# A change to a kernel

A Trainium2 kernel in Tile. Each change is traced through the code before it is run; then its result is given, and at the end why.

## The inputs

From the reference program:

~~~python
D_MODEL = 1024
BATCH = 1
SEQ = 512
DEPTH = 1
POOL_WINDOWS = (2, 4, 8, 16)
POOL_GROUPS = 4
POOL_W = D_MODEL // 2
POOL_GC = POOL_W // POOL_GROUPS
HEAD_DIM = 64
B_HEADS = 8
B_W = B_HEADS * HEAD_DIM
IDX_HEADS = 8
IDX_DIM = 32
DSA_TOPK = 256
C_HEADS = 8
C_KV_GROUPS = 2
C_W = C_HEADS * HEAD_DIM
KVW = C_KV_GROUPS * HEAD_DIM
CMP_LEN = 32
CMP_STRIDE = 16
SLC_LEN = 64
SLC_N = 16
WIN = 512
FORCE_BONUS = 1e4
N_BRANCH = 3
QBLK = 128
LN_EPS = 1e-5
NEG = -1e30
ALPHA = (2 * DEPTH) ** 0.25
BETA = (8 * DEPTH) ** -0.25
IN_WIDTHS = (POOL_W, POOL_W,
             B_W, HEAD_DIM, HEAD_DIM, B_W,
             IDX_HEADS * IDX_DIM, IDX_DIM, IDX_HEADS,
             C_W, KVW, KVW, KVW, KVW, KVW, KVW,
             C_HEADS * 3, C_W,
             N_BRANCH * D_MODEL)
N_IN = sum(IN_WIDTHS)
kernel_name = "hybrid_pool_dsa_nsa_deepnorm"
_drawn_inputs = setup_inputs
def setup_inputs(seed: int = 0) -> dict:
    key = jax.random.key(seed)
    ks = jax.random.split(key, 19)
    nrm = lambda k, shape, s: jax.random.normal(k, shape, jnp.float32) * s
    L, D = DEPTH, D_MODEL
    return {
        "x": nrm(ks[0], (BATCH, SEQ, D), 1.0),
        "w_in": nrm(ks[1], (L, D, N_IN), D ** -0.5),
        "b_in": nrm(ks[2], (L, N_IN), 0.02),
        "pool_w": nrm(ks[3], (L, POOL_GROUPS, POOL_GC, POOL_GC), POOL_GC ** -0.5),
        "pool_b": nrm(ks[4], (L, POOL_GROUPS, POOL_GC), 0.02),
        "pool_scale": 1.0 + nrm(ks[5], (L, POOL_W), 0.02),
        "cmp_pos_k": nrm(ks[6], (L, CMP_LEN, HEAD_DIM), 0.1),
        "cmp_pos_v": nrm(ks[7], (L, CMP_LEN, HEAD_DIM), 0.1),
        "cmp_w1_k": nrm(ks[8], (L, CMP_LEN * HEAD_DIM, HEAD_DIM), (CMP_LEN * HEAD_DIM) ** -0.5),
        "cmp_w2_k": nrm(ks[9], (L, HEAD_DIM, HEAD_DIM), HEAD_DIM ** -0.5),
        "cmp_w1_v": nrm(ks[10], (L, CMP_LEN * HEAD_DIM, HEAD_DIM), (CMP_LEN * HEAD_DIM) ** -0.5),
        "cmp_w2_v": nrm(ks[11], (L, HEAD_DIM, HEAD_DIM), HEAD_DIM ** -0.5),
        "w_proj_a": nrm(ks[12], (L, POOL_W, D), POOL_W ** -0.5 * BETA),
        "w_proj_b": nrm(ks[13], (L, B_W, D), B_W ** -0.5 * BETA),
        "w_proj_c": nrm(ks[14], (L, C_W, D), C_W ** -0.5 * BETA),
        "w_o": nrm(ks[15], (L, D, D), D ** -0.5 * BETA),
        "ln_g": 1.0 + nrm(ks[16], (L, D), 0.02),
        "ln_b": nrm(ks[17], (L, D), 0.02),
    }
def setup_inputs(seed=0):
    import zlib
    import numpy as np
    out = dict(_drawn_inputs(seed))
    spreads = {}
    factors = {'b_in': 8.0,
     'pool_b': 8.0,
     'pool_scale': 8.0,
     'cmp_pos_k': 8.0,
     'cmp_pos_v': 8.0,
     'cmp_w1_k': 8.0,
     'cmp_w2_k': 8.0,
     'cmp_w1_v': 4.354,
     'cmp_w2_v': 4.023,
     'w_proj_b': 3.043,
     'w_proj_c': 2.923,
     'ln_g': 2.86,
     'ln_b': 2.874}
    for name, (base, spread) in spreads.items():
        noise = np.random.default_rng([zlib.crc32(name.encode()), seed]).standard_normal(out[name].shape)
        drawn = base * np.exp(spread * noise) if base else spread * noise
        out[name] = __import__('jax').numpy.asarray(drawn.astype(out[name].dtype))
    for name, factor in factors.items():
        out[name] = (out[name] * factor).astype(out[name].dtype)
    return out
~~~

## The kernel

This version passes the check below.

~~~python
from contextlib import ExitStack
import concourse.bass as bass
import concourse.tile as tile
from concourse import mybir
from concourse._compat import with_exitstack
F32 = mybir.dt.float32
F32R = mybir.dt.float32r
BF = mybir.dt.bfloat16
F16 = mybir.dt.float16
AF = mybir.ActivationFunctionType
OP = mybir.AluOpType
AX = mybir.AxisListType
PSUM = bass.MemoryType.PSUM
S = 512
D = 1024
NT = S // 128
KT = D // 128
NEG = -1e30
MARK = -3e38
PSC = 2.0 ** 14
ALPHA = 2.0 ** 0.25
NV = 352
I_IQ, I_KK, I_CQ, I_KC, I_VC, I_CZ, I_BQ, I_BZ, I_AX, I_AZ, I_G = (
    1, 3, 5, 9, 10, 11, 15, 19, 23, 27, 31)
NTILES = I_G + 24
@with_exitstack
def trunk(ctx, tc, a, out, dbg=None):
    nc = tc.nc
    dbg = dbg or (lambda *_: None)
    cp = ctx.enter_context(tc.tile_pool(name="cp", bufs=1))
    big = ctx.enter_context(tc.tile_pool(name="big", bufs=1))
    wp = ctx.enter_context(tc.tile_pool(name="wp", bufs=3))
    sp = ctx.enter_context(tc.tile_pool(name="sp", bufs=4))
    pd = ctx.enter_context(tc.tile_pool(name="pd", bufs=3, space=PSUM))
    pq = ctx.enter_context(tc.tile_pool(name="pq", bufs=3, space=PSUM))
    pv = ctx.enter_context(tc.tile_pool(name="pv", bufs=2, space=PSUM))
    NU, NB = 28, 7
    def U(name, dt=F32, shape=(128, 2, 512)):
        return big.tile(list(shape), dt, tag="U", name=name, bufs=NU)
    def B(name, dt=F32, shape=(128, 512)):
        return big.tile(list(shape), dt, tag="B", name=name, bufs=NB)
    def sm(name, n=8):
        return sp.tile([128, n], F32, tag="sm", name=name, bufs=24)
    def dps(name, shape=(128, 512)):
        return pd.tile(list(shape), F32, tag="pd", name=name)
    def qps(name, shape=(128, 512)):
        return pq.tile(list(shape), F32, tag="pq", name=name)
    def f(ap):
        return ap.bitcast(F32)
    def split(h, l, src):
        nc.scalar.activation(h, src, AF.Copy)
        nc.vector.tensor_sub(l, src, f(h))
    def mm3(ps, wh, wl, rh, rl, start, stop):
        nc.tensor.matmul(ps, wh, rh, start=start, stop=False)
        nc.tensor.matmul(ps, wh, rl, start=False, stop=False)
        nc.tensor.matmul(ps, wl, rh, start=False, stop=stop)
    def const(name):
        t = cp.tile(list(a[name].shape), F32, name=name)
        nc.sync.dma_start(t, a[name])
        return t
    def load_w(src, n, tag="w"):
        st = wp.tile([128, 1024], F32, tag="wst", name=f"{tag}_st")
        h = wp.tile([128, 1024], F32R, tag="wh", name=f"{tag}_h")
        l = wp.tile([128, 1024], F32R, tag="wl", name=f"{tag}_l")
        with tc.high_priority():
            nc.sync.dma_start(st[:, :n], src)
            split(h[:, :n], l[:, :n], st[:, :n])
        return h, l
    xh = [U(f"xh{i}", F32R) for i in range(4)]
    xl = [U(f"xl{i}", F32R) for i in range(4)]
    with tc.high_priority():
        for k in range(KT):
            st = B("xst")
            nc.sync.dma_start(st, a["xT"][:, k, :])
            split(xh[k // 2][:, k % 2, :], xl[k // 2][:, k % 2, :], st)
    def X(part, k, s0=0, s1=S):
        return (xh, xl)[part][k // 2][:, k % 2, s0:s1]
    bias = const("bias")
    bhalf = cp.tile([128, NTILES], F32, name="bhalf")
    nc.vector.tensor_scalar(bhalf, bias, 0.5, None, op0=OP.mult)
    cmask = const("cmask")
    def dense(i, m=128, s0=0):
        wh, wl = load_w(a["wt"][i], 1024, f"w{i}")
        ps = dps(f"d{i}")
        n = S - s0
        for k in range(KT):
            w = slice(k * 128, k * 128 + m)
            mm3(ps[:m, :n], wh[:, w], wl[:, w], X(0, k, s0), X(1, k, s0), k == 0, k == KT - 1)
        return ps[:, :n], bias[:, i:i + 1]
    def hi(dst, src, b):
        nc.scalar.activation(dst, src, AF.Identity, bias=b)
    def lo(dst, src, b, h):
        nc.vector.scalar_tensor_tensor(dst, src, b, f(h), op0=OP.add, op1=OP.subtract)
    LOW, UPP = slice(0, 64), slice(64, 128)
    def keystack(name, ps, b, r):
        o = LOW if r == UPP else UPP
        kk = U(name, F32R)
        hi(kk[r, 0], ps[r], b[r])
        hi(kk[o, 0], ps[r], b[r])
        lo(kk[r, 1], ps[r], b[r], kk[r, 0])
        lo(kk[o, 1], ps[r], b[r], kk[r, 0])
        return kk
    ps, b = dense(0, m=96)
    KI = cp.tile([128, 512], F32R, name="ki")
    hi(KI[64:96], ps[64:96], b[64:96])
    hi(KI[0:32], ps[64:96], b[64:96])
    lo(KI[32:64], ps[64:96], b[64:96], KI[64:96])
    lo(KI[96:128], ps[64:96], b[64:96], KI[64:96])
    KB = keystack("kb", ps, b, LOW)
    QI = []
    for i in range(2):
        ps, b = dense(I_IQ + i, s0=128)
        for hh in range(4):
            if hh % 2 == 0:
                q2 = U(f"qi{i}{hh}", F32R)
            q = q2[:, hh % 2, :384]
            r = [slice(32 * (hh ^ z), 32 * (hh ^ z) + 32) for z in range(4)]
            hi(q[r[0]], ps[r[0]], b[r[0]])
            hi(q[r[1]], ps[r[0]], b[r[0]])
            lo(q[r[2]], ps[r[0]], b[r[0]], q[r[0]])
            lo(q[r[3]], ps[r[0]], b[r[0]], q[r[0]])
            QI.append(q)
    bve = cp.tile([128, NV], F32, name="bve")
    nc.sync.dma_start(bve, bass.AP(tensor=a["bve"].tensor, offset=a["bve"].offset, ap=[[0, 128], [1, NV]]))
    wvh, wvl = [], []
    for c in range(4):
        st = U(f"wvst{c}", F32, (128, 2, NV))
        h = U(f"wvh{c}", F32R, (128, 2, NV))
        l = U(f"wvl{c}", F32R, (128, 2, NV))
        nc.sync.dma_start(st, a["wve"][:, 2 * c:2 * c + 2, :])
        split(h, l, st)
        wvh.append(h)
        wvl.append(l)
    V = [cp.tile([128, NT, 320], BF, name=f"v{p}") for p in range(3)]
    IW = cp.tile([128, NT, 8], F32, name="iw")
    GS = cp.tile([128, NT, 24], F32, name="gs")
    for t in range(NT):
        ps = dps(f"ve{t}")[:, :NV]
        for k in range(KT):
            mm3(ps, X(0, k, t * 128, t * 128 + 128), X(1, k, t * 128, t * 128 + 128),
                wvh[k // 2][:, k % 2, :], wvl[k // 2][:, k % 2, :], k == 0, k == KT - 1)
        v = B("v32")[:, :NV]
        nc.vector.tensor_add(v, ps, bve)
        r = B("vr")[:, :320]
        nc.scalar.activation(V[0][:, t, :], v[:, :320], AF.Copy)
        nc.vector.tensor_sub(r, v[:, :320], V[0][:, t, :])
        nc.scalar.activation(V[1][:, t, :], r, AF.Copy)
        nc.vector.tensor_sub(V[2][:, t, :], r, V[1][:, t, :])
        nc.vector.tensor_scalar(IW[:, t, :], v[:, 320:328], 8 ** -0.5 * 32 ** -0.5, None, op0=OP.mult)
        g = sm("g", 24)
        nc.scalar.activation(g, v[:, 328:352], AF.Tanh, scale=0.5)
        nc.vector.tensor_scalar(GS[:, t, :], g, 1.0, PSC * 0.5, op0=OP.add, op1=OP.mult)
    negm = {}
    for j in range(1, NT):
        n = (j + 1) * 128
        acc = cp.tile([128, n], F32, name=f"acc{j}")
        for h in range(8):
            ps = qps(f"is{j}{h}")[:, :n]
            nc.tensor.matmul(ps, QI[h][:, (j - 1) * 128:j * 128], KI[:, :n], start=True, stop=True)
            rel = B("rel")[:, :n]
            nc.scalar.activation(rel, ps, AF.Relu)
            if h == 0:
                nc.vector.tensor_scalar(acc, rel, IW[:, j, 0:1], None, op0=OP.mult)
            else:
                nc.vector.scalar_tensor_tensor(acc, rel, IW[:, j, h:h + 1], acc, op0=OP.mult, op1=OP.add)
        dg = acc[:, j * 128:n]
        nc.vector.tensor_add(dg, dg, cmask[:, 384:512])
        dbg(f"score{j}", acc)
        m8 = sm("m8")
        for _ in range(16):
            nc.vector.max(m8, acc)
            nc.vector.match_replace(acc, m8, acc, MARK)
        nc.vector.tensor_scalar(acc, acc, MARK, NEG, op0=OP.not_equal, op1=OP.mult)
        negm[j] = acc
        dbg(f"negm{j}", acc)
    def queries(i, name):
        ps, b = dense(i)
        q = U(name, F32R)
        for hh, r, o in ((0, LOW, UPP), (1, UPP, LOW)):
            hi(q[r, hh], ps[r], b[r])
            lo(q[o, hh], ps[r], b[r], q[r, hh])
        return q
    ident = const("ident")
    KCH = cp.tile([128, 2, 32], F32R, name="kch")
    KCL = cp.tile([128, 2, 32], F32R, name="kcl")
    VC = [cp.tile([128, 2, 4, 64], BF, name=f"vc{p}") for p in range(3)]
    def compress(i, nm, m):
        pos = const("pos" + nm)
        w1s = U("w1s", F32, (128, 16, 64))
        w1h = U("w1h", F32R, (128, 16, 64))
        w1l = U("w1l", F32R, (128, 16, 64))
        nc.sync.dma_start(w1s, a["w1" + nm])
        split(w1h, w1l, w1s)
        w2s = const("w2" + nm)
        w2h = cp.tile([64, m], F32R, name="w2h" + nm)
        w2l = cp.tile([64, m], F32R, name="w2l" + nm)
        split(w2h, w2l, w2s)
        ps, b = dense(i)
        bk = U("bk", F32, (128, 2, 31, 16))
        for g in range(2):
            r = (LOW, UPP)[g]
            for hf in range(2):
                nc.vector.scalar_tensor_tensor(
                    bk[64 * hf:64 * hf + 64, g],
                    ps[r, 16 * hf:16 * hf + 496].rearrange("p (n l) -> p n l", l=16), b[r],
                    pos[r, None, 16 * hf:16 * hf + 16].to_broadcast([64, 31, 16]),
                    op0=OP.add, op1=OP.add)
        bh = U("bkh", F32R, (128, 62, 16))
        bl = U("bkl", F32R, (128, 62, 16))
        split(bh, bl, bk.rearrange("p g n l -> p (g n) l"))
        ps = qps("cp" + nm)[:62, :64]
        for l in range(16):
            mm3(ps, bh[:, :, l], bl[:, :, l], w1h[:, l, :], w1l[:, l, :], l == 0, l == 15)
        hs = sp.tile([62, 64], F32, name="hs", bufs=1)
        th = sp.tile([62, 64], F32, name="th", bufs=1)
        h2 = sp.tile([62, 64], F32, name="h2", bufs=1)
        nc.vector.tensor_copy(hs, ps)
        nc.scalar.activation(th, hs, AF.Tanh, scale=0.5)
        nc.vector.scalar_tensor_tensor(h2, th, 1.0, hs, op0=OP.add, op1=OP.mult)
        pt = qps("cpt" + nm)
        nc.tensor.transpose(pt[:64, :62], h2, ident[:62, :62])
        z = sp.tile([64, 2, 4, 32], F32, name="hz", bufs=1)
        nc.vector.memset(z, 0.0)
        for g in range(2):
            nc.scalar.activation(z[:, g, :, :31], pt[:64, None, 31 * g:31 * g + 31].to_broadcast([64, 4, 31]),
                                 AF.Copy, scale=0.5)
        zh = sp.tile([64, 2, 4, 32], F32R, name="hth", bufs=1)
        zl = sp.tile([64, 2, 4, 32], F32R, name="htl", bufs=1)
        split(zh, zl, z)
        return zh, zl, w2h, w2l
    def compressed():
        HH, HL, w2h, w2l = compress(I_KC, "k", 128)
        ps = qps("kc")[:, :64].rearrange("p (g n) -> p g n", g=2)
        mm3(ps, w2h, w2l, HH[:, :, 0, :], HL[:, :, 0, :], True, True)
        split(KCH, KCL, ps)
        HH, HL, w2h, w2l = compress(I_VC, "v", 64)
        bmask = const("bmask")
        v32 = sp.tile([128, 2, 64], F32, name="vc32", bufs=1)
        for g in range(2):
            ps = qps("vc")[:, :64]
            mm3(ps, HH[:, g].rearrange("p r n -> p (r n)"), HL[:, g].rearrange("p r n -> p (r n)"),
                w2h, w2l, True, True)
            nc.vector.tensor_copy(v32[:, g], ps)
        dbg("vc32", v32)
        for p in range(3):
            v1 = sp.tile([128, 2, 64], BF, name="vc1", bufs=2)
            nc.vector.tensor_copy(v1, v32)
            if p < 2:
                nc.vector.tensor_sub(v32, v32, v1)
            for g in range(2):
                nc.vector.tensor_mul(VC[p][:, g], v1[:, g, None, :].to_broadcast([128, 4, 64]),
                                     bmask[:, :, None].to_broadcast([128, 4, 64]))
    def silu2(i, dst):
        ps, b = dense(i)
        nc.scalar.activation(dst, ps, AF.Tanh, scale=0.5, bias=bhalf[:, i:i + 1])
        nc.vector.tensor_scalar(dst, dst, 1.0, None, op0=OP.add)
        nc.vector.scalar_tensor_tensor(dst, ps, b, dst, op0=OP.add, op1=OP.mult)
    def gates(i, name):
        z = U(name)
        for e in range(2):
            silu2(i + e, z[:, e])
        return z
    PARTS = ((0, 0), (0, 1), (0, 2), (1, 0), (1, 1))
    def unit(acc, j, p0, npair, Q, K, mask, vcol, gate, start):
        n = (j + 1) * 128
        nk = j + 1
        nh = 2 * npair
        s = U("s", F32, (128, 1024))[:, :nh * n].rearrange("p (i n) -> p i n", n=n)
        mx = sm("mx", 4)
        den = sm("den", 4)
        for i in range(nh):
            ps = qps("qk")[:, :n]
            q = Q[p0 + i // 2][:, i % 2, j * 128:(j + 1) * 128]
            nc.tensor.matmul(ps, q, K[:, 0, :n], start=True, stop=False)
            nc.tensor.matmul(ps, q, K[:, 1, :n], start=False, stop=True)
            nc.vector.tensor_tensor_reduce(s[:, i], ps, mask, 1.0, -3e38, OP.add, OP.max, mx[:, i:i + 1])
        nb = sm("nb", 4)
        nc.vector.tensor_scalar(nb[:, :nh], mx[:, :nh], -0.125, None, op0=OP.mult)
        for i in range(nh):
            nc.scalar.activation(s[:, i], s[:, i], AF.Exp, scale=0.125, bias=nb[:, i:i + 1],
                                 accum_out=den[:, i:i + 1])
        r = sm("r", 4)
        nc.vector.reciprocal(r[:, :nh], den[:, :nh])
        if gate is None:
            nc.vector.tensor_scalar(r[:, :nh], r[:, :nh], PSC, None, op0=OP.mult)
        else:
            nc.vector.tensor_mul(r[:, :nh], r[:, :nh], gate)
        p = U("p", F16, (128, 2, 1024))
        for i in range(nh):
            c = slice(i * n, i * n + n)
            nc.scalar.activation(p[:, 0, c], s[:, i], AF.Copy, scale=r[:, i:i + 1])
            nc.vector.scalar_tensor_tensor(p[:, 1, c], s[:, i], r[:, i:i + 1], p[:, 0, c],
                                           op0=OP.mult, op1=OP.subtract)
        pt = U("pt", F16, (128, 2, 8, 128))
        for z in range(2):
            nc.sync.dma_start_transpose(pt[:, z, :nh * nk, :], p[:, z, :nh * n])
        pw = [pt[:, z, :nh * nk, :].rearrange("p (i k) t -> p i k t", k=nk) for z in range(2)]
        for k in range(nk):
            for z, vp in PARTS:
                for hf in range(2):
                    nc.tensor.matmul(acc[64 * hf:64 * hf + 64, p0:p0 + npair, :], V[vp][:, k, vcol:vcol + 64],
                                     pw[z][:, hf::2, k, :], start=start, stop=False, skip_group_check=True)
                start = False
    def units(acc, j, Q, K, mask, vcol, gate, start):
        if j < 2:
            unit(acc, j, 0, 2, Q, K, mask, vcol, gate, start)
        else:
            for p in range(2):
                unit(acc, j, p, 1, Q, K, mask, vcol, None if gate is None else gate[:, 2 * p:2 * p + 2],
                     start and p == 0)
    def cmp_probs(g, Q):
        ps = qps("sc").rearrange("p (j h n) -> p j h n", j=4, h=4)
        for j in range(NT):
            for h in range(4):
                q = Q[h // 2][:, h % 2, j * 128:(j + 1) * 128]
                nc.tensor.matmul(ps[:, j, h, :], q, KCH[:, g, :], start=True, stop=False)
                nc.tensor.matmul(ps[:, j, h, :], q, KCL[:, g, :], start=False, stop=True)
        s = sp.tile([128, 4, 4, 32], F32, name="cs", bufs=1)
        for j in range(NT):
            nc.vector.tensor_add(s[:, j], ps[:, j], mcmp[:, j, None, :].to_broadcast([128, 4, 32]))
        sv = s.rearrange("p j h n -> p (j h) n")
        mx = sm("cmx", 16)
        nc.vector.tensor_reduce(mx, sv, AX.X, OP.max)
        nc.vector.tensor_sub(sv, sv, mx[:, :, None].to_broadcast([128, 16, 32]))
        nc.scalar.activation(sv, sv, AF.Exp, scale=0.125)
        den = sm("cden", 16)
        nc.vector.tensor_reduce(den, sv, AX.X, OP.add)
        r = sm("cr", 16)
        nc.vector.reciprocal(r, den)
        rv = r.rearrange("p (j h) -> p j h", h=4)
        nc.vector.tensor_mul(rv, rv, GS[:, :, 12 * g:12 * g + 12:3])
        nc.vector.tensor_scalar(rv[:, 0], rv[:, 0], rowv, None, op0=OP.mult)
        nc.vector.tensor_mul(sv, sv, r[:, :, None].to_broadcast([128, 16, 32]))
        p = sp.tile([128, 2, 512], F16, name="cpp", bufs=1)
        s2 = s.rearrange("p j h n -> p (j h n)")
        nc.scalar.activation(p[:, 0], s2, AF.Copy)
        nc.vector.tensor_sub(p[:, 1], s2, p[:, 0])
        pt = sp.tile([128, 2, 4, 128], F16, name="cpt", bufs=1)
        for z in range(2):
            nc.sync.dma_start_transpose(pt[:, z], p[:, z])
        return pt
    def cmp_av(acc, j, g, pt):
        first = True
        for e in range(2):
            for z, vp in PARTS:
                nc.tensor.matmul(acc[:, e, :], VC[vp][:, g, 2 * e:2 * e + 2, :].rearrange("p a d -> p (a d)"),
                                 pt[:, z, j, :], start=first, stop=False, skip_group_check=True)
                first = False
    def finish(acc, j, Z, YH, YL):
        y = sp.tile([128, 2, 128], F32, name="y32", bufs=2)
        c = slice(j * 128, j * 128 + 128)
        nc.vector.scalar_tensor_tensor(y, acc, 0.5 / PSC, Z[:, :, c], op0=OP.mult, op1=OP.mult)
        nc.scalar.activation(YH[:, :, c], y, AF.Copy)
        nc.vector.tensor_sub(YL[:, :, c], y, f(YH[:, :, c]))
        return y
    def psum_acc(name):
        return pv.tile([128, 2, 128], F32, tag="pv", name=name)
    mcmp, rowv = const("mcmp"), const("rowv")
    YC, YB, YA = [], [], []
    for g in range(2):
        ps, b = dense(I_KK + g)
        K2 = [keystack(f"kk{g}{i}", ps, b, (LOW, UPP)[i]) for i in range(2)]
        Q = [queries(I_CQ + 2 * g + e, f"cq{g}{e}") for e in range(2)]
        if g == 0:
            compressed()
        Z = gates(I_CZ + 2 * g, f"zc{g}")
        YC.append((U(f"ych{g}", F32R), U(f"ycl{g}", F32R)))
        pt = cmp_probs(g, Q)
        for j in range(NT):
            acc = psum_acc(f"yc{g}{j}")
            cmp_av(acc, j, g, pt)
            gv = GS[:, j, :].rearrange("p (h b) -> p h b", b=3)
            for br in range(2):
                units(acc, j, Q, K2[br], cmask[:, (3 - j) * 128:], 64 + 128 * br + 64 * g,
                      gv[:, 4 * g:4 * g + 4, 1 + br], False)
            y = finish(acc, j, Z, *YC[g])
            dbg(f"yc{g}{j}", y)
    for g in range(2):
        Q = [queries(I_BQ + 2 * g + e, f"bq{g}{e}") for e in range(2)]
        Z = gates(I_BZ + 2 * g, f"zb{g}")
        YB.append((U(f"ybh{g}", F32R), U(f"ybl{g}", F32R)))
        for j in range(NT):
            acc = psum_acc(f"yb{g}{j}")
            units(acc, j, Q, KB, cmask[:, 384:] if j == 0 else negm[j], 0, None, True)
            y = finish(acc, j, Z, *YB[g])
            dbg(f"yb{g}{j}", y)
    plw = B("plw", F32, (128, 4, 128))
    nc.sync.dma_start(plw, a["pool_w"])
    plh = cp.tile([128, 4, 128], F32R, name="plh")
    pll = cp.tile([128, 4, 128], F32R, name="pll")
    split(plh, pll, plw)
    plb, pls, rcnt = const("pool_b"), const("pool_scale"), const("rcnt")
    for g in range(4):
        w = 2 << g
        ps, b = dense(I_AX + g)
        z = B("za")
        silu2(I_AZ + g, z)
        nc.gpsimd.tensor_scalar(z, z, pls[:, g:g + 1], 0.5, op0=OP.mult, op1=OP.mult)
        x0 = B("x0")
        nc.scalar.activation(x0, ps, AF.Identity, bias=b)
        cur = x0
        for i in range(g + 1):
            nxt = B("xs")
            sft = 1 << i
            nc.gpsimd.tensor_add(nxt[:, sft:], cur[:, sft:], cur[:, :S - sft])
            nc.gpsimd.tensor_copy(nxt[:, :sft], cur[:, :sft])
            cur = nxt
        po = B("po")
        nc.vector.scalar_tensor_tensor(po, cur, 1.0 / w, x0, op0=OP.mult, op1=OP.subtract)
        e = sm("pe", 16)
        nc.vector.tensor_mul(e[:, :w - 1], cur[:, :w - 1], rcnt[:, :w - 1])
        nc.vector.tensor_sub(po[:, :w - 1], e[:, :w - 1], x0[:, :w - 1])
        ph = U("phl", F32R)
        split(ph[:, 0], ph[:, 1], po)
        ps = dps("pool")
        mm3(ps, plh[:, g], pll[:, g], ph[:, 0], ph[:, 1], True, True)
        y = B("ya")
        nc.vector.scalar_tensor_tensor(y, ps, plb[:, g:g + 1], z, op0=OP.add, op1=OP.mult)
        if g % 2 == 0:
            YA.append((U(f"yah{g}", F32R), U(f"yal{g}", F32R)))
        split(YA[g // 2][0][:, g % 2], YA[g // 2][1][:, g % 2], y)
        dbg(f"ya{g}", y)
    Y = (YA, YB, YC)
    MH = [U(f"mh{i}", F32R) for i in range(4)]
    ML = [U(f"ml{i}", F32R) for i in range(4)]
    for d in range(KT):
        tg = []
        for br in range(3):
            i = I_G + 3 * d + br
            ps, b = dense(i)
            t = B("tg")
            nc.scalar.activation(t, ps, AF.Tanh, scale=0.5, bias=bhalf[:, i:i + 1])
            tg.append(t)
        for br in range(3):
            wh, wl = load_w(a["wp"][br, d], 512, f"wp{br}")
            ps = dps("pp")
            for e in range(4):
                w = slice(e * 128, e * 128 + 128)
                yh, yl = Y[br][e // 2]
                mm3(ps, wh[:, w], wl[:, w], yh[:, e % 2], yl[:, e % 2], e == 0, e == 3)
            nc.vector.scalar_tensor_tensor(tg[br], tg[br], 1.0, ps, op0=OP.add, op1=OP.mult)
            if br:
                nc.gpsimd.tensor_add(tg[0], tg[0], tg[br])
        split(MH[d // 2][:, d % 2], ML[d // 2][:, d % 2], tg[0])
        dbg(f"m{d}", tg[0])
    lng, lnb = U("lng", F32, (128, 1024)), U("lnb", F32, (128, 1024))
    for t_, nme in ((lng, "ln_g"), (lnb, "ln_b")):
        nc.sync.dma_start(t_, bass.AP(tensor=a[nme].tensor, offset=a[nme].offset, ap=[[0, 128], [1, D]]))
    Zt = [U(f"z{i}", F32, (128, 1024)) for i in range(NT)]
    for t in range(NT):
        nc.sync.dma_start(Zt[t], a["x"][t * 128:(t + 1) * 128, :])
        nc.gpsimd.tensor_scalar(Zt[t], Zt[t], ALPHA, 1.0, op0=OP.mult, op1=OP.mult)
    for hf in range(2):
        WO = []
        for c in range(4):
            h, l = U(f"woh{hf}{c}", F32R), U(f"wol{hf}{c}", F32R)
            st = wp.tile([128, 2, 512], F32, tag="wst", name="wo_st")
            nc.sync.dma_start(st, a["wo"][hf, c])
            split(h, l, st)
            WO.append((h, l))
        for t in range(NT):
            ps = dps("wo")
            c = slice(t * 128, (t + 1) * 128)
            for k in range(KT):
                wh, wl = WO[k // 2]
                mm3(ps, MH[k // 2][:, k % 2, c], ML[k // 2][:, k % 2, c], wh[:, k % 2], wl[:, k % 2],
                    k == 0, k == KT - 1)
            z = Zt[t][:, hf * 512:(hf + 1) * 512]
            nc.vector.scalar_tensor_tensor(z, ps, 0.5, z, op0=OP.mult, op1=OP.add)
            if hf == 0:
                continue
            z = Zt[t]
            st = sm("bst", 12)
            for q in range(2):
                nc.vector.bn_stats(st[:, 6 * q:6 * q + 6], z[:, 512 * q:512 * q + 512])
            mv = sm("mv", 2)
            nc.vector.bn_aggr(mv, st)
            ve = sm("ve", 1)
            nc.vector.tensor_scalar(ve, mv[:, 1:2], 1e-5, None, op0=OP.add)
            y = sm("rs", 1)
            nc.scalar.activation(y, ve, AF.Sqrt)
            nc.vector.reciprocal(y, y)
            e = sm("nw", 1)
            nc.vector.tensor_mul(e, y, y)
            nc.vector.tensor_mul(e, e, ve)
            nc.vector.tensor_scalar(e, e, -0.5, 1.5, op0=OP.mult, op1=OP.add)
            nc.vector.tensor_mul(y, y, e)
            nc.vector.tensor_scalar(z, z, mv[:, 0:1], y, op0=OP.subtract, op1=OP.mult)
            nc.vector.tensor_mul(z, z, lng)
            nc.vector.tensor_add(z, z, lnb)
            nc.sync.dma_start(out[t * 128:(t + 1) * 128, :], z)
def layout(v):
    import numpy as np
    v = {k: np.asarray(x) for k, x in v.items()}
    x, w, b = v["x"][0], v["w_in"][0], v["b_in"][0]
    names = ["a_x", "a_z", "b_q", "b_k", "b_v", "b_z", "i_q", "i_k", "i_w", "c_q", "c_kc", "c_vc", "c_ks",
             "c_vs", "c_kw", "c_vw", "c_g", "c_z", "g"]
    widths = [512, 512, 512, 64, 64, 512, 256, 32, 8, 512, 128, 128, 128, 128, 128, 128, 24, 512, 3072]
    col, o = {}, 0
    for n, wd in zip(names, widths):
        col[n] = np.arange(o, o + wd)
        o += wd
    tiles = [np.concatenate([col["b_k"], col["i_k"], col["i_k"]])]
    tiles += np.split(col["i_q"], 2)
    for g in range(2):
        tiles.append(np.concatenate([col[n][64 * g:64 * g + 64] for n in ("c_ks", "c_kw")]))
    for n in ("c_q", "c_kc", "c_vc", "c_z", "b_q", "b_z", "a_x", "a_z"):
        tiles += np.split(col[n], len(col[n]) // 128)
    for d in range(8):
        tiles += [col["g"][1024 * br + 128 * d:1024 * br + 128 * d + 128] for br in range(3)]
    ix = np.stack(tiles)
    vi = np.concatenate([col[n] for n in ("b_v", "c_vs", "c_vw", "i_w", "c_g")])
    c = np.ascontiguousarray
    r = {
        "x": x,
        "xT": c(x.T.reshape(8, 128, S).transpose(1, 0, 2)),
        "wt": c(w.reshape(8, 128, -1)[:, :, ix].transpose(2, 1, 0, 3).reshape(NTILES, 128, 1024)),
        "bias": c(b[ix].T),
        "wve": c(w[:, vi].reshape(8, 128, NV).transpose(1, 0, 2)),
        "bve": c(b[vi]),
        "wp": c(np.stack([v[n][0] for n in ("w_proj_a", "w_proj_b", "w_proj_c")])
                .reshape(3, 4, 128, 8, 128).transpose(0, 3, 2, 1, 4).reshape(3, 8, 128, 512)),
        "wo": c(v["w_o"][0].reshape(4, 2, 128, 2, 512).transpose(3, 0, 2, 1, 4).reshape(2, 4, 128, 1024)),
        "pool_w": c(v["pool_w"][0].transpose(1, 0, 2)),
        "pool_b": c(v["pool_b"][0].T),
        "pool_scale": c(v["pool_scale"][0].reshape(4, 128).T),
        "ln_g": v["ln_g"][0], "ln_b": v["ln_b"][0],
    }
    for n in "kv":
        p = v["cmp_pos_" + n][0].T
        r["pos" + n] = c(np.concatenate([p, p]))
        r["w1" + n] = c(v["cmp_w1_" + n][0].reshape(2, 16, 64, 64).transpose(0, 2, 1, 3).reshape(128, 16, 64))
    r["w2k"] = c(np.concatenate([v["cmp_w2_k"][0]] * 2, 1))
    r["w2v"] = c(v["cmp_w2_v"][0])
    f4 = np.float32
    t = np.arange(128)
    r["cmask"] = np.concatenate([np.zeros((128, 384), f4), np.where(t[None] <= t[:, None], 0, NEG).astype(f4)], 1)
    r["ident"] = np.eye(128, dtype=f4)
    n = np.arange(32)
    tt = (np.arange(4)[None, :] * 128 + t[:, None])[:, :, None]
    r["mcmp"] = np.where((16 * n + 31 <= tt) & (n < 31), 0, NEG).astype(f4)
    r["rowv"] = (t >= 31).astype(f4)[:, None]
    r["bmask"] = (t[:, None] // 32 == np.arange(4)[None]).astype(f4)
    r["rcnt"] = c(np.broadcast_to((1.0 / np.arange(1, 17)).astype(f4), (128, 16)))
    return {k: c(x) for k, x in r.items()}
def kernel(**inputs):
    import concourse.bacc as _bacc
    from concourse.bass_utils import run_bass_kernel_spmd as _run
    nc = _bacc.Bacc("TRN2", target_bir_lowering=False, num_devices=1)
    arrays, args = {}, {}
    for name, v in layout(inputs).items():
        arrays[f"in_{name}_dram"] = v
        args[name] = nc.dram_tensor(f"in_{name}_dram", v.shape, mybir.dt.from_np(v.dtype), kind="ExternalInput").ap()
    out = nc.dram_tensor("out_0_dram", (S, D), F32, kind="ExternalOutput").ap()
    with tile.TileContext(nc) as tc:
        trunk(tc, args, out)
    r = _run(nc, [arrays], core_ids=[0])
    return r.results[0]["out_0_dram"].reshape(1, S, D)
~~~

## The check

Each version is built for the chip and then run in the instruction-level simulator with its race detector on. The run must end, and the outputs must be finite and agree with the reference within bounds. A version can fail by a data race, a semaphore race, a deadlock, NaN or inf, wrong values, a read of memory that it has not written, or a refusal by the build. The simulator fills memory that was never written with NaN and refuses most reads of bytes that still belong to an earlier tile. Tile gives a tile its slot at its first write; tiles of one tag take their slots in the order in which the code first writes them, while other ready work may be reordered; a deadlock over slots is found when the kernel is built.

## Change 1, to the kernel above

~~~diff
--- before.py
+++ after.py
@@ -34,9 +34,11 @@
     pd = ctx.enter_context(tc.tile_pool(name="pd", bufs=3, space=PSUM))
     pq = ctx.enter_context(tc.tile_pool(name="pq", bufs=3, space=PSUM))
     pv = ctx.enter_context(tc.tile_pool(name="pv", bufs=2, space=PSUM))
-    NU, NB = 28, 7
+    NU, NT_, NB = 20, 12, 7
     def U(name, dt=F32, shape=(128, 2, 512)):
         return big.tile(list(shape), dt, tag="U", name=name, bufs=NU)
+    def T(name, dt=F32, shape=(128, 1024)):
+        return big.tile(list(shape), dt, tag="T", name=name, bufs=NT_)
     def B(name, dt=F32, shape=(128, 512)):
         return big.tile(list(shape), dt, tag="B", name=name, bufs=NB)
     def sm(name, n=8):
@@ -120,13 +122,13 @@
             lo(q[r[2]], ps[r[0]], b[r[0]], q[r[0]])
             lo(q[r[3]], ps[r[0]], b[r[0]], q[r[0]])
             QI.append(q)
-    bve = cp.tile([128, NV], F32, name="bve")
+    bve = B("bve", F32, (128, NV))
     nc.sync.dma_start(bve, bass.AP(tensor=a["bve"].tensor, offset=a["bve"].offset, ap=[[0, 128], [1, NV]]))
     wvh, wvl = [], []
     for c in range(4):
-        st = U(f"wvst{c}", F32, (128, 2, NV))
-        h = U(f"wvh{c}", F32R, (128, 2, NV))
-        l = U(f"wvl{c}", F32R, (128, 2, NV))
+        st = T(f"wvst{c}", F32, (128, 2, NV))
+        h = T(f"wvh{c}", F32R, (128, 2, NV))
+        l = T(f"wvl{c}", F32R, (128, 2, NV))
         nc.sync.dma_start(st, a["wve"][:, 2 * c:2 * c + 2, :])
         split(h, l, st)
         wvh.append(h)
@@ -166,13 +168,16 @@
         dg = acc[:, j * 128:n]
         nc.vector.tensor_add(dg, dg, cmask[:, 384:512])
         dbg(f"score{j}", acc)
-        m8 = sm("m8")
+        negm[j] = acc
+    def topk():
         for _ in range(16):
-            nc.vector.max(m8, acc)
-            nc.vector.match_replace(acc, m8, acc, MARK)
-        nc.vector.tensor_scalar(acc, acc, MARK, NEG, op0=OP.not_equal, op1=OP.mult)
-        negm[j] = acc
-        dbg(f"negm{j}", acc)
+            for j in (3, 2, 1):
+                m8 = sm("m8")
+                nc.vector.max(m8, negm[j])
+                nc.vector.match_replace(negm[j], m8, negm[j], MARK)
+        for j in (1, 2, 3):
+            nc.vector.tensor_scalar(negm[j], negm[j], MARK, NEG, op0=OP.not_equal, op1=OP.mult)
+            dbg(f"negm{j}", negm[j])
     def queries(i, name):
         ps, b = dense(i)
         q = U(name, F32R)
@@ -186,17 +191,16 @@
     VC = [cp.tile([128, 2, 4, 64], BF, name=f"vc{p}") for p in range(3)]
     def compress(i, nm, m):
         pos = const("pos" + nm)
-        w1s = U("w1s", F32, (128, 16, 64))
-        w1h = U("w1h", F32R, (128, 16, 64))
-        w1l = U("w1l", F32R, (128, 16, 64))
+        w1s = T("w1s", F32, (128, 16, 64))
+        w1h = T("w1h", F32R, (128, 16, 64))
+        w1l = T("w1l", F32R, (128, 16, 64))
         nc.sync.dma_start(w1s, a["w1" + nm])
         split(w1h, w1l, w1s)
-        w2s = const("w2" + nm)
-        w2h = cp.tile([64, m], F32R, name="w2h" + nm)
-        w2l = cp.tile([64, m], F32R, name="w2l" + nm)
+        w2s, w2h, w2l = B("w2s", F32, (64, m)), B("w2h", F32R, (64, m)), B("w2l", F32R, (64, m))
+        nc.sync.dma_start(w2s, a["w2" + nm])
         split(w2h, w2l, w2s)
         ps, b = dense(i)
-        bk = U("bk", F32, (128, 2, 31, 16))
+        bk = T("bk", F32, (128, 2, 31, 16))
         for g in range(2):
             r = (LOW, UPP)[g]
             for hf in range(2):
@@ -205,8 +209,8 @@
                     ps[r, 16 * hf:16 * hf + 496].rearrange("p (n l) -> p n l", l=16), b[r],
                     pos[r, None, 16 * hf:16 * hf + 16].to_broadcast([64, 31, 16]),
                     op0=OP.add, op1=OP.add)
-        bh = U("bkh", F32R, (128, 62, 16))
-        bl = U("bkl", F32R, (128, 62, 16))
+        bh = T("bkh", F32R, (128, 62, 16))
+        bl = T("bkl", F32R, (128, 62, 16))
         split(bh, bl, bk.rearrange("p g n l -> p (g n) l"))
         ps = qps("cp" + nm)[:62, :64]
         for l in range(16):
@@ -219,13 +223,13 @@
         nc.vector.scalar_tensor_tensor(h2, th, 1.0, hs, op0=OP.add, op1=OP.mult)
         pt = qps("cpt" + nm)
         nc.tensor.transpose(pt[:64, :62], h2, ident[:62, :62])
-        z = sp.tile([64, 2, 4, 32], F32, name="hz", bufs=1)
+        z = B("hz", F32, (64, 2, 4, 32))
         nc.vector.memset(z, 0.0)
         for g in range(2):
             nc.scalar.activation(z[:, g, :, :31], pt[:64, None, 31 * g:31 * g + 31].to_broadcast([64, 4, 31]),
                                  AF.Copy, scale=0.5)
-        zh = sp.tile([64, 2, 4, 32], F32R, name="hth", bufs=1)
-        zl = sp.tile([64, 2, 4, 32], F32R, name="htl", bufs=1)
+        zh = B("hth", F32R, (64, 2, 4, 32))
+        zl = B("htl", F32R, (64, 2, 4, 32))
         split(zh, zl, z)
         return zh, zl, w2h, w2l
     def compressed():
@@ -265,7 +269,7 @@
         n = (j + 1) * 128
         nk = j + 1
         nh = 2 * npair
-        s = U("s", F32, (128, 1024))[:, :nh * n].rearrange("p (i n) -> p i n", n=n)
+        s = T("s")[:, :nh * n].rearrange("p (i n) -> p i n", n=n)
         mx = sm("mx", 4)
         den = sm("den", 4)
         for i in range(nh):
@@ -285,13 +289,13 @@
             nc.vector.tensor_scalar(r[:, :nh], r[:, :nh], PSC, None, op0=OP.mult)
         else:
             nc.vector.tensor_mul(r[:, :nh], r[:, :nh], gate)
-        p = U("p", F16, (128, 2, 1024))
+        p = T("p", F16, (128, 2, 1024))
         for i in range(nh):
             c = slice(i * n, i * n + n)
             nc.scalar.activation(p[:, 0, c], s[:, i], AF.Copy, scale=r[:, i:i + 1])
             nc.vector.scalar_tensor_tensor(p[:, 1, c], s[:, i], r[:, i:i + 1], p[:, 0, c],
                                            op0=OP.mult, op1=OP.subtract)
-        pt = U("pt", F16, (128, 2, 8, 128))
+        pt = T("pt", F16, (128, 2, 8, 128))
         for z in range(2):
             nc.sync.dma_start_transpose(pt[:, z, :nh * nk, :], p[:, z, :nh * n])
         pw = [pt[:, z, :nh * nk, :].rearrange("p (i k) t -> p i k t", k=nk) for z in range(2)]
@@ -315,7 +319,7 @@
                 q = Q[h // 2][:, h % 2, j * 128:(j + 1) * 128]
                 nc.tensor.matmul(ps[:, j, h, :], q, KCH[:, g, :], start=True, stop=False)
                 nc.tensor.matmul(ps[:, j, h, :], q, KCL[:, g, :], start=False, stop=True)
-        s = sp.tile([128, 4, 4, 32], F32, name="cs", bufs=1)
+        s = T("cs", F32, (128, 4, 4, 32))
         for j in range(NT):
             nc.vector.tensor_add(s[:, j], ps[:, j], mcmp[:, j, None, :].to_broadcast([128, 4, 32]))
         sv = s.rearrange("p j h n -> p (j h) n")
@@ -331,11 +335,11 @@
         nc.vector.tensor_mul(rv, rv, GS[:, :, 12 * g:12 * g + 12:3])
         nc.vector.tensor_scalar(rv[:, 0], rv[:, 0], rowv, None, op0=OP.mult)
         nc.vector.tensor_mul(sv, sv, r[:, :, None].to_broadcast([128, 16, 32]))
-        p = sp.tile([128, 2, 512], F16, name="cpp", bufs=1)
+        p = T("cpp", F16, (128, 2, 512))
         s2 = s.rearrange("p j h n -> p (j h n)")
         nc.scalar.activation(p[:, 0], s2, AF.Copy)
         nc.vector.tensor_sub(p[:, 1], s2, p[:, 0])
-        pt = sp.tile([128, 2, 4, 128], F16, name="cpt", bufs=1)
+        pt = T("cpt", F16, (128, 2, 4, 128))
         for z in range(2):
             nc.sync.dma_start_transpose(pt[:, z], p[:, z])
         return pt
@@ -375,6 +379,8 @@
                       gv[:, 4 * g:4 * g + 4, 1 + br], False)
             y = finish(acc, j, Z, *YC[g])
             dbg(f"yc{g}{j}", y)
+        if g == 0:
+            topk()
     for g in range(2):
         Q = [queries(I_BQ + 2 * g + e, f"bq{g}{e}") for e in range(2)]
         Z = gates(I_BZ + 2 * g, f"zb{g}")
@@ -386,8 +392,8 @@
             dbg(f"yb{g}{j}", y)
     plw = B("plw", F32, (128, 4, 128))
     nc.sync.dma_start(plw, a["pool_w"])
-    plh = cp.tile([128, 4, 128], F32R, name="plh")
-    pll = cp.tile([128, 4, 128], F32R, name="pll")
+    plh = B("plh", F32R, (128, 4, 128))
+    pll = B("pll", F32R, (128, 4, 128))
     split(plh, pll, plw)
     plb, pls, rcnt = const("pool_b"), const("pool_scale"), const("rcnt")
     for g in range(4):
~~~

### Trace

**Step 1. The diff, hunk by hunk.**
- Pool sizes: tag U drops from 28 to 20 slots of 4 KiB. A new tag T has 12 slots of 4 KiB. B stays at 7 slots.
- `bve` moves from `cp` to B. `wvst`, `wvh`, `wvl` move from U to T.
- Index selection: the 16 rounds of `max` / `match_replace` leave the score loop and become `topk()`, interleaved over j = 3, 2, 1 with a fresh `m8` (tag sm) each time.
- `compress`: `w1s/w1h/w1l`, `bk`, `bkh`, `bkl` go from U to T. `w2s/w2h/w2l` and `hz/hth/htl` go to B.
- `unit`: `s`, `p`, `pt` go from U to T. `cmp_probs`: `cs`, `cpp`, `cpt` go from `sp` to T.
- The call `topk()` sits after the g = 0 trip of the C branch.
- `plh`, `pll` go from `cp` to B.

**Step 2. Space.** U and T together take 32 × 4096 = 131072 bytes per partition, against 28 × 4096 = 114688 before: 16384 more. Removed from `cp` are `bve` 1408, the two `w2` triples 1536 + 768, and `plh`/`pll` 4096. Removed from `sp` are 3 × 1024 and 3 × 2048. That is 17024 bytes, so the unpadded total shrinks by 640. Each new B tile is at most 2048 bytes and each new T tile at most 4096, so no slot grows. The space closes.

**Step 3. Does T have enough slots?** In the `wve` load the order is st, h, l per c. At c = 3 the six earlier h/l tiles are live, with st3, h3, l3 making 9 of 12. In `compress` at most `w1s/w1h/w1l/bk/bkh/bkl` are live, 6. In the branches `cpt` stays for four j trips beside `s`, `p`, `pt`, 4. All are at or below 12.

**Step 4. Does B have enough slots?** While V is built, `bve`, `v32` and `vr` are live: 3. In `compress`, `w2h`, `w2l`, `hz`, `hth`, `htl` are live: 5; the k set ends with the `kc` matmuls, before the v set begins. In the pool branch at g = 3, `plh`, `pll`, `za`, `x0`, `cur`, `nxt` make 6, and `po` with the last `cur` also gives 6. The merge loop holds three `tg` after `plh` and `pll` are finished. Seven suffices.

**Step 5. Is `negm[j]` finished before it is read?** The three `acc` tiles are separate `cp` tiles, fully written at h = 0 and masked on the diagonal. `topk()` stands in the code before the B branch, where `negm[j]` is first used as a mask. For each j every round reads the `negm[j]` that the previous round wrote, all through `nc.vector` on tiles, and Tile derives the waits from the tile accesses. Sixteen rounds of 8 remove 256 entries, as before. For j = 1 (256 columns) all entries become MARK, and `not_equal` then gives 0 everywhere. The masked future keys could matter there, but the order of operations within one j is unchanged, so the values match the earlier arithmetic. Each `m8` is one of 24 sm slots and lives for two instructions.

**Step 6. Does U have enough slots up to the B branch?** `xh` and `xl` are 4 + 4 tiles, and every `dense` reads them through `X`, up to the gates at `I_G`. Up to the scores there are 8 + `kb` 1 + four `qi` = 13. In the C branch, g = 0 holds 8 + 1 + `K2` 2 + `Q` 2 + `Z` 1 + `ych/ycl` 2 = 16. Trip g = 1 adds the older Y pair: 18. In the B branch, g = 0 holds 8 + `kb` 1 + YC 4 + `Q` 2 + `Z` 1 + YB 2 = 18. At g = 1, when `finish` first writes `ybh1` and `ybl1`, the sum is 8 + 1 + 4 + 2 + 1 + 4 = 20. This fits with nothing left.

**Step 7. The pool branch.** `kb`, `Q` and `Z` have now had their last reads. Live are 8 of `xh/xl`, YC 4 and YB 4: 16. At g = 0, `ph = U("phl", F32R)` makes 17; its readers end with the `pool` matmuls, and then `yah0`, `yal0` bring the total to 18.
- g = 1: `phl` makes 19, and is released.
- g = 2: `phl` makes 19, is released, and `split(YA[g // 2][0]..., YA[g // 2][1]...)` first writes `yah2` and `yal2`: 20.
- g = 3: `split(ph[:, 0], ph[:, 1], po)` needs a slot for the fourth `phl`, the 21st tile.

Can any of the 20 be released before that write?
- `xh/xl`: no. `dense(I_G + 3 * d + br)` still reads them, later in the code.
- YC, YB and YA0: no. `yh, yl = Y[br][e // 2]` reads all of them in the merge loop.
- `yah2/yal2`: no. Their half `g % 2 == 1` is written in this very trip, from `y`, which needs the `pool` matmul, which needs `phl`.

That closes a cycle: `phl` waits for a slot, and the releases wait for work that depends on `phl`.

**Step 8. Could reordering avoid it?** Tiles of tag U are first written in code order, so `yah2/yal2` precede the last `phl`, and the merge cannot finish without YA. Freeing `xh/xl` early would mean running all 24 gate projections first. Their 24 results sit in `tg` tiles of B, which has 7 slots, and each d's `tg` group must combine with the projected Y before it is freed. Independently, the merge loop writes `MH` and `ML`, still from U. At d = 0 the split needs two slots beyond 8 + 12 = 20, with `xh/xl` needed for d = 1 and Y needed through d = 7. At d = 6 the need is 8 + 12 + 8 = 28, exactly the old `NU`.

**Step 9. Remaining places.** `cmp_probs` writes all of `cs` before reading it, and its `cpp` planes are both written before the transposes. `hz` is zeroed by `memset` before the partial activation. `w2h` is written over all `m` columns by `split`. Nothing here reads unwritten bytes, and partition ranges and dtypes keep their earlier form.

**Step 10. Weighing.** The moved tiles are sound in T and B, and the moved selection stays ordered before its reader. What was not reduced is the set of long-lived U tiles: 20 slots face a requirement of 21 in the pool branch and 28 in the merge. This is certain on every schedule that respects the write order, and is met while the slots are assigned. The forecast is a deadlock over tag U, found by the build, with `phl` at g = 3 the first tile without a slot in code order.

Verdict before the run: it deadlocks (chance of passing: 3 in 100).

### Result

The version deadlocked.

~~~text
DeadlockException: Deadlock detected!
Tile wp0_h_4533 (needed by I-4536, InstActivation from kernel.py::53) is waiting for a slot of tag 'wh' of pool 'wp' (bufs=3); all of that tag's slots are held by w31_h_4434, w32_h_4467, w33_h_4500.
Tile w34_st_4596 (needed by I-4599, InstDMACopy from kernel.py::68) is waiting for a slot of tag 'wst' of pool 'wp' (bufs=3); all of that tag's slots are held by wp0_st_4532, wp1_st_4552, wp2_st_4573.
Tile phl_4414 (needed by I-4415, InstActivation from kernel.py::53) is waiting for a slot of tag 'U' of pool 'big' (bufs=20); all of that tag's slots are held by xh0_76, xh1_77, xh2_78, xh3_79, xl0_80, xl1_81, xl2_82, xl3_83, yah0_4137, yah2_4324, yal0_4138, yal2_4325, ybh0_3146, ybh1_3663, ybl0_3147, ybl1_3664, ych0_1026, ych1_2180, ycl0_1027, ycl1_2181.
If the tiles on a line above must be live at the same time, raise bufs= for their tag or give some of them another tag.
  line 561, in kernel: with tile.TileContext(nc) as tc:
~~~

## Trying a fix

Step 7 found this fault: `phl_4414` waits for tag `U`, whose 20 slots hold the listed `xh`, `xl`, `yah`, `yal`, `ybh`, `ybl`, `ych` and `ycl` tiles. Step 8 adds `MH` and `ML`. A repair can house `phl` and those eight in idle `T`, within the same space.

~~~diff
--- before.py
+++ after.py
@@ -417,5 +417,5 @@
         nc.vector.tensor_mul(e[:, :w - 1], cur[:, :w - 1], rcnt[:, :w - 1])
         nc.vector.tensor_sub(po[:, :w - 1], e[:, :w - 1], x0[:, :w - 1])
-        ph = U("phl", F32R)
+        ph = T("phl", F32R, (128, 2, 512))
         split(ph[:, 0], ph[:, 1], po)
         ps = dps("pool")
@@ -428,6 +428,6 @@
         dbg(f"ya{g}", y)
     Y = (YA, YB, YC)
-    MH = [U(f"mh{i}", F32R) for i in range(4)]
-    ML = [U(f"ml{i}", F32R) for i in range(4)]
+    MH = [T(f"mh{i}", F32R, (128, 2, 512)) for i in range(4)]
+    ML = [T(f"ml{i}", F32R, (128, 2, 512)) for i in range(4)]
     for d in range(KT):
         tg = []
~~~

`U` then holds exactly 20 through the pool branch and the merge. `T`, free after the B branch, holds at most one required `phl`, then eight of 12. Afterwards `lng`, `lnb`, four `Zt` and eight `WO` tiles need 14 of `U`; the second half reuses released ones. Slot sizes stay 4096 bytes, so space is unchanged. The remaining risk is a fault hidden behind the deadlock, in `B` or in the moved `topk()`; the recount finds none. Chance of passing: 92 in 100.

The patched version passed the check.

The build and the check now accept the 20, 12 and 7 slots with `phl`, `MH` and `ML` in T; nothing ran on a chip. The patch cures the fault and gives up no part of the change. No run tested either hunk alone. The forecast's "`U` then holds exactly 20 through the pool branch" is false: 16 are live as that branch begins, and 20 only from `yah2`/`yal2` on.

## Why change 1 failed

The rule comes from the message and the code: a slot is freed only after its tile's last access, and the tiles of one tag take their slots in code order. A first write therefore never gets through when the release of every holder depends on that write.

With 28 slots, `phl` was the 21st tile and had room, and the merge's 8 + 12 + 8 = 28 just fitted. The `wh` and `wst` lines are likely downstream: `w31` to `w33` feed gate projections whose PSUM tiles of tag `pd` follow the blocked `pool` tile.

On a chip the fault cannot be met, since the build produced no program; the patch cures it for the check.

On a chip. The build stops while the instructions are being ordered, so no program exists and nothing reaches a chip.

The trace in hindsight. Step 7 decided it: its count to a 21st tile at g = 3 holds. Step 8's second shortage, `MH`/`ML` at d = 0, was not run; the patched version moves them to T.

Step 5 is false: "Sixteen rounds of 8 remove 256 entries". Sixteen times eight is 128. Its "For j = 1 (256 columns) all entries become MARK, and `not_equal` then gives 0 everywhere" is false too: 128 of the 256 are marked, and the other 128 get NEG. Its conclusion stands, since the order of rounds within each j is unchanged.

The patched version keeps 20, 12 and 7 slots, `topk()` and the tiles moved to T and B, so its pass settles, for this check, the doubts about `B` and the moved `topk()`.

To carry over. When a change lowers `bufs` for a shared tag or adds tiles to it, list the tiles of that tag still to be read or written at each new first write through the last phase, including half-written tiles whose second half depends on the tile being placed; moving tiles out lowers the peak only if they are live there.
